# A change to a kernel

A Trainium2 kernel in Tile for eight cores. Each change is traced through the code before it is run; then its result is given, and at the end why.

## The inputs

From the reference program:

~~~python
D_MODEL = 2048
BATCH = 1
SEQ = 512
DEPTH = 1
D_MIX = D_MODEL
NSA_WIDTH = D_MIX // 2
NSA_HEAD_DIM = 64
NSA_HEADS = NSA_WIDTH // NSA_HEAD_DIM
NSA_KV_HEADS = 4
NSA_GROUP = NSA_HEADS // NSA_KV_HEADS
NSA_KV_WIDTH = NSA_KV_HEADS * NSA_HEAD_DIM
CMP_BLOCK = 32
CMP_STRIDE = 16
CMP_HIDDEN = 4 * NSA_HEAD_DIM
SEL_BLOCK = 64
SEL_TOP = 8
SEL_BONUS = 1.0e4
WINDOW = 512
Q_BLOCK = 128
HGRN_WIDTH = D_MIX - NSA_WIDTH
HGRN_HEAD_DIM = 128
HGRN_HEADS = HGRN_WIDTH // HGRN_HEAD_DIM
HGRN_CHUNK = 64
EPS = 1e-6
NEG_INF = -1e30
IN_SPLITS = [NSA_WIDTH] + [NSA_KV_WIDTH] * 6 + [3 * NSA_HEADS, NSA_WIDTH] + [HGRN_WIDTH] * 4
D_IN = sum(IN_SPLITS)
kernel_name = "hymba_nsa_hgrn2_layer"
_drawn_inputs = setup_float32
def setup_float32(seed: int = 0) -> dict:
    key = jax.random.key(0)
    ks = jax.random.split(key, 16)
    nrm = lambda k, shape, s: jax.random.normal(k, shape, dtype=jnp.float32) * s
    gain = lambda k, shape: 1.0 + nrm(k, shape, 0.02)
    return {
        "x": nrm(ks[0], (BATCH, SEQ, D_MODEL), 1.0),
        "norm_in": gain(ks[1], (DEPTH, D_MODEL)),
        "w_in": nrm(ks[2], (DEPTH, D_MODEL, D_IN), D_MODEL ** -0.5),
        "cmp_pe_k": nrm(ks[3], (DEPTH, CMP_BLOCK, NSA_HEAD_DIM), 0.1),
        "cmp_w1_k": nrm(ks[4], (DEPTH, CMP_BLOCK * NSA_HEAD_DIM, CMP_HIDDEN), (CMP_BLOCK * NSA_HEAD_DIM) ** -0.5),
        "cmp_w2_k": nrm(ks[5], (DEPTH, CMP_HIDDEN, NSA_HEAD_DIM), CMP_HIDDEN ** -0.5),
        "cmp_pe_v": nrm(ks[6], (DEPTH, CMP_BLOCK, NSA_HEAD_DIM), 0.1),
        "cmp_w1_v": nrm(ks[7], (DEPTH, CMP_BLOCK * NSA_HEAD_DIM, CMP_HIDDEN), (CMP_BLOCK * NSA_HEAD_DIM) ** -0.5),
        "cmp_w2_v": nrm(ks[8], (DEPTH, CMP_HIDDEN, NSA_HEAD_DIM), CMP_HIDDEN ** -0.5),
        "lower_bounds": nrm(ks[9], (DEPTH + 1, HGRN_WIDTH), 0.1),
        "nsa_out_norm": gain(ks[10], (DEPTH, NSA_WIDTH)),
        "hgrn_out_norm": gain(ks[11], (DEPTH, HGRN_WIDTH)),
        "w_out": nrm(ks[12], (DEPTH, D_MIX, D_MODEL), D_MIX ** -0.5),
        "final_norm": gain(ks[13], (D_MODEL,)),
    }
def setup_float32(seed=0):
    import zlib
    import numpy as np
    out = dict(_drawn_inputs(seed))
    spreads = {}
    factors = {'norm_in': 2.769,
     'cmp_pe_k': 8.0,
     'nsa_out_norm': 32.608,
     'hgrn_out_norm': 31.459,
     'final_norm': 7.692,
     'cmp_pe_v': 4.57}
    for name, (base, spread) in spreads.items():
        noise = np.random.default_rng([zlib.crc32(name.encode()), seed]).standard_normal(out[name].shape)
        drawn = base * np.exp(spread * noise) if base else spread * noise
        out[name] = __import__('jax').numpy.asarray(drawn.astype(out[name].dtype))
    for name, factor in factors.items():
        out[name] = (out[name] * factor).astype(out[name].dtype)
    return out
def setup_inputs():
    return {k: jnp.asarray(v).astype(jnp.bfloat16) for k, v in setup_float32(0).items()}
~~~

## The kernel

This version passes the check below. Lines that stand in the diff are not repeated here, as marked.

~~~python
import numpy as np
import ml_dtypes
import concourse.bass as bass
from concourse import mybir
BF = mybir.dt.bfloat16
F32 = mybir.dt.float32
ACT = mybir.ActivationFunctionType
ALU = mybir.AluOpType
AX = mybir.AxisListType
S = 512
D = 2048
NT = 4
NK = 16
NEG = -1e30
EPS = 1e-6
def input_shard_spec():
    return {}
def _consts():
    p = np.arange(128)[:, None]
    f = np.arange(128)[None, :]
    ident = (p == f).astype(np.float32)
    m1 = np.where(f > p, NEG, 0.0)
    m2 = np.where(p > f, NEG, 0.0)
    mc1 = np.full((128, NT, 32), NEG)
    n = np.arange(32)
    for i in range(NT):
        t = 128 * i + np.arange(128)
        ok = (16 * n[None, :] + 31 <= t[:, None]) & (n[None, :] < 31)
        mc1[:, i, :] = np.where(ok, 0.0, NEG)
    mc2 = np.full((128, 512), NEG)
    t = np.arange(512)
    for nn in range(31):
        mc2[nn] = np.where(t >= 16 * nn + 31, 0.0, NEG)
    hm = np.zeros((128, 8, 128))
    for l in range(7):
        L = 1 << l
# ... lines 37 to 44 stand in the diff
    for b in range(2):
        a = pos[:, 512 * b:512 * (b + 1)]
        a[0] = s
        a[1] = s
        a[2 + 2 * b] = 1.0
        a[3 + 2 * b] = 1.0
    a = pos[:, 1024:]
    ce = 16.0 * np.arange(31) + 31 - 256
    a[0, :31] = ce
    a[1, :31] = ce
    a[6, :31] = 1.0
    a[7, :31] = 1.0
    return pos.astype(ml_dtypes.bfloat16)
def _slopes():
# ... lines 59 to 107 stand in the diff
        wT1 = sb.tile([128, NK, 128], BF, name="wT1")
        wT2 = sb.tile([128, NK, 128], BF, name="wT2")
        wT3 = sb.tile([128, NK, 128], BF, name="wT3")
        wT4 = sb.tile([128, NK, 128], BF, name="wT4")
# ... lines 112 to 150 stand in the diff
        for a in range(2):
# ... lines 152 to 167 stand in the diff
        fA = sb.tile([128, 1], F32, name="fA")
        fnB = sb.tile([128, 1], F32, name="fnB")
# ... lines 170 to 182 stand in the diff
        nc.vector.tensor_scalar(rstd[:], ss[:], 1.0 / D, EPS, op0=ALU.mult, op1=ALU.add)
        rpow(rstd[:], rstd[:])
        hrstd = sb.tile([128, NT], F32, name="hrstd")
        nc.vector.tensor_scalar(hrstd[:], rstd[:], 0.5, None, op0=ALU.mult)
# ... lines 187 to 201 stand in the diff
                nc.tensor.matmul(rb[:, i * 128:(i + 1) * 128], lhsT=rh[:, q, i:i + 1].to_broadcast([128, 128]),
                                 rhs=ident, start=(q == 0), stop=(q == 1))
        rbc = sb.tile([128, S], F32, name="rbc")
        nc.vector.tensor_copy(rbc[:], rb[:])
        def projT(w):
            b = bank()
            for k in range(NK):
                nc.tensor.matmul(b[:], lhsT=w[:, k, :], rhs=hT[:, k, :], start=(k == 0), stop=(k == NK - 1))
            return b
        def projN(w, n, i):
            b = bank()
            for k in range(NK):
# ... lines 214 to 226 stand in the diff
        b = projT(wT3)
        qaug = [sb.tile([128, S], BF, name=f"qaug{h}") for h in range(2)]
# ... lines 229 to 248 stand in the diff
        nc.vector.tensor_copy(hb[:], hid3[:, :, 31:32])
        u = sb.tile([128, 4, 31], F32, name="u")
        nc.vector.tensor_tensor(u[:], hid3[:, :, 0:31], hb[:].to_broadcast([128, 4, 31]), op=ALU.add)
        u2 = sb.tile([128, 4, 31], F32, name="u2")
        nc.vector.tensor_tensor(u2[:], u[:], u[:], op=ALU.mult)
        nc.vector.tensor_scalar(u2[:], u2[:], 0.044715, 1.0, op0=ALU.mult, op1=ALU.add)
# ... lines 255 to 261 stand in the diff
            nc.tensor.matmul(kcp[:, 0:31], lhsT=w2[:, hh, :], rhs=ge[:, hh, 0:31], start=(hh == 0), stop=(hh == 1))
        nc.vector.tensor_scalar(kcaug[0:64, 0:31], kcp[0:64, 0:31], 0.5, None, op0=ALU.mult)
        vcp = bank("pm")
        for hh in range(2):
# ... lines 266 to 333 stand in the diff
            for h in range(nh):
# ... lines 335 to 375 stand in the diff
                nc.tensor.matmul(sc[:, h * 128:(h + 1) * 128], lhsT=kcaug[0:72, :], rhs=qaug[h][0:72, ti], start=True, stop=False)
                nc.tensor.matmul(sc[:, h * 128:(h + 1) * 128], lhsT=ident, rhs=mc2[:, ti], start=False, stop=True)
            nc.scalar.activation(pc[:].rearrange("p h t -> p (h t)"), sc[:, 0:256], ACT.Exp)
            ob = bank("ob")
            o3 = ob[:, 0:390].rearrange("p (h b d) -> p h b d", h=2, b=3)
            for h in range(2):
                nc.tensor.matmul(o3[:, h, 2, :], lhsT=pc[:, h, :], rhs=vcaug[:], start=True, stop=True)
                for a in range(2):
                    st = bank("st")
                    for j in range(i + 1):
                        nc.tensor.matmul(st[:, j * 128:(j + 1) * 128], lhsT=kaug[a][0:72, j * 128:(j + 1) * 128],
                                         rhs=qaug[h][0:72, ti], start=True, stop=(j < i))
                    nc.tensor.matmul(st[:, i * 128:n], lhsT=ident, rhs=m2, start=False, stop=True)
                    pT = wk.tile([128, 512], BF, name="pT", tag="pT")
                    nc.scalar.activation(pT[:, 0:n], st[:, 0:n], ACT.Exp)
                    for j in range(i + 1):
                        nc.tensor.matmul(o3[:, h, a, :], lhsT=pT[:, j * 128:(j + 1) * 128], rhs=vaug[a][:, j, :],
                                         start=(j == 0), stop=(j == i))
            sc6 = wk.tile([128, 2, 3], F32, name="sc6", tag="sc6")
            nc.vector.tensor_scalar(sc6[:], o3[:, :, :, 64], 1e-30, None, op0=ALU.max)
            nc.vector.reciprocal(sc6[:], sc6[:])
            g3 = gt[:, i, :].rearrange("p (h b) -> p h b", h=2)
            nc.vector.tensor_tensor(sc6[:, :, 0:2], sc6[:, :, 0:2], g3[:, :, 1:3], op=ALU.mult)
            nc.vector.tensor_tensor(sc6[:, :, 2:3], sc6[:, :, 2:3], g3[:, :, 0:1], op=ALU.mult)
            oc = wk.tile([128, 2, 64], F32, name="oc", tag="oc")
            for h in range(2):
                nc.vector.tensor_scalar(oc[:, h, :], o3[:, h, 0, 0:64], sc6[:, h, 0:1], None, op0=ALU.mult)
                for bb in (1, 2):
# ... lines 404 to 477 stand in the diff
~~~

## The check

Each version is built for the chip and then run in the instruction-level simulator with its race detector on. The run must end, and the outputs must be finite and agree with the reference within bounds. A version can fail by a data race, a semaphore race, a deadlock, NaN or inf, wrong values, a read of memory that it has not written, or a refusal by the build. The simulator fills memory that was never written with NaN and refuses most reads of bytes that still belong to an earlier tile. Tile gives a tile its slot at its first write; tiles of one tag take their slots in the order in which the code first writes them, while other ready work may be reordered; a deadlock over slots is found when the kernel is built. The race detector takes semaphore waits and drains, with what follows from them, as order. Queue order serves between TensorE's matmuls and transposes, except in the row-tile case below; on another engine it does not order a compute instruction's write after an earlier compute instruction's read, whatever the distance. It also counts as data races, when nothing orders them, two engines on one PSUM bank and 32-partition quadrant, reads included; two matmuls from different row tiles of one tiling mode into one bank and quadrant; and two Pool instructions in which different Q7 cores both read or both write the same 16 partitions, the cores being counted from each operand's start partition. A wait on an engine's compute instruction covers its earlier compute instructions. Most reads of SBUF or PSUM bytes last written under another tensor's name are refused, padding included.

## Change 1, to the kernel above

~~~diff
--- before.py
+++ after.py
@@ -37,8 +37,8 @@
         same = (p // (2 * L)) == (f // (2 * L))
         hm[:, l, :] = same & ((p % (2 * L)) < L) & ((f % (2 * L)) >= L)
     hm[:, 7, :] = ident
-    c = np.concatenate([ident, m1, m2, mc1.reshape(128, -1), mc2, hm.reshape(128, -1)], axis=1)
-    return c.astype(ml_dtypes.bfloat16)
+    c = np.concatenate([m1, m2, mc1.reshape(128, -1), mc2, hm.reshape(128, -1)], axis=1)
+    return ident.astype(ml_dtypes.bfloat16), c.astype(ml_dtypes.bfloat16)
 def _augc():
     pos = np.zeros((8, 512 * 2 + 128), np.float32)
     s = np.arange(512) - 256.0
@@ -59,49 +59,50 @@
     s = (2.0 ** (-8.0 * np.arange(1, 17) / 16)).astype(np.float32)
     hi = s.astype(ml_dtypes.bfloat16)
     lo = (s - hi.astype(np.float32)).astype(ml_dtypes.bfloat16)
-    out = np.zeros((8, 2, 32), ml_dtypes.bfloat16)
+    out = np.zeros((8, NT, 2, 32), ml_dtypes.bfloat16)
     for c in range(8):
         for h in range(2):
-            out[c, h, 0] = hi[2 * c + h]
-            out[c, h, 1] = lo[2 * c + h]
-    return out.reshape(8, 64)
+            out[c, :, h, 0] = hi[2 * c + h]
+            out[c, :, h, 1] = lo[2 * c + h]
+    return out.reshape(8, NT * 64)
 def kernel(tc, ins, outs):
     nc = tc.nc
     pid = nc.sync.partition_id()
     grp = pid // 2
+    apid = nc.scalar.partition_id()
     sp = nc.sync
+    aq = nc.scalar
     w_in = ins["w_in"][0]
-    cdram = nc.inline_tensor(_consts(), name="cpack")
+    GRP = [list(range(8))]
+    idn, cpk = _consts()
+    idram = nc.inline_tensor(idn, name="ipack")
+    cdram = nc.inline_tensor(cpk, name="cpack")
     adram = nc.inline_tensor(_augc(), name="apack")
     sdram = nc.inline_tensor(_slopes(), name="spack")
     with tc.sbuf_pool(name="sb", bufs=1) as sb, tc.sbuf_pool(name="wk", bufs=3) as wk, \
             tc.psum_pool(name="ps", bufs=1) as ps:
-        NB = {"pj": 2, "lg": 2, "st": 2, "ob": 1, "pm": 1}
-        def bank(tag="pj", dt=F32):
+        NB = {"mm": 3, "st": 2, "ob": 2, "pm": 1}
+        def bank(tag="mm", dt=F32):
             return ps.tile([128, 512 if dt == F32 else 1024], dt, name=tag, tag=tag, bufs=NB[tag])
-        mhalf = sb.tile([128, 4], F32, name="mhalf")
+        mhalf = sb.tile([128, 8], F32, name="mhalf")
         nc.gpsimd.memset(mhalf[:], -0.5)
         def rpow(dst, src):
             nc.gpsimd.tensor_tensor(dst, src, mhalf[:, 0:src.shape[1]], op=ALU.pow)
+        identt = sb.tile([128, 128], BF, name="identt")
+        ident = identt[:]
+        aq.dma_start(out=ident, in_=idram[:, :])
+        rows = sb.tile([128, 128], BF, name="rows")
+        nc.vector.memset(rows[:], 0.0)
+        aq.dma_start(out=rows[0:16, :], in_=ins["norm_in"][0].rearrange("(k p) -> k p", p=128))
+        aq.dma_start(out=rows[96:98, :], in_=ins["lower_bounds"][:, bass.ds(apid * 128, 128)])
+        aq.dma_start(out=rows[98:99, :], in_=ins["nsa_out_norm"][:, bass.ds(apid * 128, 128)])
+        aq.dma_start(out=rows[99:100, :], in_=ins["hgrn_out_norm"][:, bass.ds(apid * 128, 128)])
+        aq.dma_start(out=rows[32:48, :], in_=ins["cmp_pe_k"][0].rearrange("(j h) d -> j (h d)", h=2))
+        aq.dma_start(out=rows[64:80, :], in_=ins["cmp_pe_v"][0].rearrange("(j h) d -> j (h d)", h=2))
         xt = sb.tile([128, NT, D], BF, name="xt", tag="xt")
         x2 = ins["x"][0].rearrange("(i p) d -> p i d", p=128)
         for i in range(NT):
             sp.dma_start(out=xt[:, i, :], in_=x2[:, i, :])
-        cp = sb.tile([128, 128 * 3 + 128 + 512 + 1024], BF, name="cp")
-        nc.scalar.dma_start(out=cp[:], in_=cdram[:, :])
-        ident = cp[:, 0:128]
-        m1 = cp[:, 128:256]
-        m2 = cp[:, 256:384]
-        mc1 = cp[:, 384:512].rearrange("p (i n) -> p i n", i=NT)
-        mc2 = cp[:, 512:1024]
-        hm = cp[:, 1024:2048].rearrange("p (l t) -> p l t", l=8)
-        rows = sb.tile([128, 128], BF, name="rows")
-        nc.vector.memset(rows[:], 0.0)
-        nc.scalar.dma_start(out=rows[0:16, :], in_=ins["norm_in"][0].rearrange("(k p) -> k p", p=128))
-        nc.scalar.dma_start(out=rows[32:48, :], in_=ins["cmp_pe_k"][0].rearrange("(j h) d -> j (h d)", h=2))
-        nc.scalar.dma_start(out=rows[64:80, :], in_=ins["cmp_pe_v"][0].rearrange("(j h) d -> j (h d)", h=2))
-        lbo = nc.scalar.partition_id()
-        nc.scalar.dma_start(out=rows[96:98, :], in_=ins["lower_bounds"][:, bass.ds(lbo * 128, 128)])
         def wload(tile, c0, off, n):
             sp.dma_start(out=tile[:, :, c0:c0 + n],
                          in_=w_in[:, bass.ds(off, n)].rearrange("(k p) c -> p k c", p=128))
@@ -112,39 +113,41 @@
         wT5 = sb.tile([128, NK, 128], BF, name="wT5")
         wN1 = sb.tile([128, NK, 262], BF, name="wN1")
         wN2 = sb.tile([128, NK, 256], BF, name="wN2")
-        wload(wT1, 0, grp * 64 + 1024, 64)
-        wload(wT1, 64, grp * 64 + 1280, 64)
+        wload(wT5, 0, pid * 128 + 4656, 128)
+        wload(wT4, 0, pid * 128 + 3632, 128)
         wload(wT2, 0, grp * 64 + 1536, 64)
         wload(wT2, 64, grp * 64 + 2048, 64)
         wload(wT3, 0, pid * 128, 128)
-        wload(wT5, 0, pid * 128 + 4656, 128)
-        wload(wT4, 0, pid * 128 + 3632, 128)
+        maug = sb.tile([128, NT, 64], BF, name="maug")
+        sp.dma_start(out=maug[:].rearrange("p i c -> p (i c)"), in_=sdram[bass.ds(pid, 1), :].to_broadcast([128, NT * 64]))
+        maug4 = maug[:].rearrange("p i (h c) -> p i h c", h=2)
+        kaug = [sb.tile([128, 512], BF, name=f"kaug{b}") for b in range(2)]
+        kcaug = sb.tile([128, 128], BF, name="kcaug")
+        nc.gpsimd.memset(kcaug[0:64, :], 0.0)
+        sp.dma_start(out=kaug[0][64:72, :], in_=adram[:, 0:512])
+        sp.dma_start(out=kaug[1][64:72, :], in_=adram[:, 512:1024])
+        sp.dma_start(out=kcaug[64:72, :], in_=adram[:, 1024:1152])
+        wload(wT1, 0, grp * 64 + 1024, 64)
+        wload(wT1, 64, grp * 64 + 1280, 64)
+        cp = sb.tile([128, 128 * 2 + 128 + 512 + 1024], BF, name="cp")
+        sp.dma_start(out=cp[:], in_=cdram[:, :])
+        m1 = cp[:, 0:128]
+        m2 = cp[:, 128:256]
+        mc1 = cp[:, 256:384].rearrange("p (i n) -> p i n", i=NT)
+        mc2 = cp[:, 384:896]
+        hm = cp[:, 896:1920].rearrange("p (l t) -> p l t", l=8)
         wload(wN1, 0, grp * 64 + 1792, 64)
         wload(wN1, 64, grp * 64 + 2304, 64)
         wload(wN1, 128, pid * 6 + 2560, 6)
         wload(wN1, 134, pid * 128 + 2608, 128)
-        w1k = sb.tile([128, NK, 256], BF, name="w1k")
-        w1v = sb.tile([128, NK, 256], BF, name="w1v")
-        sp.dma_start(out=w1k[:], in_=ins["cmp_w1_k"][0].rearrange("(k p) c -> p k c", p=128))
-        sp.dma_start(out=w1v[:], in_=ins["cmp_w1_v"][0].rearrange("(k p) c -> p k c", p=128))
-        wload(wN2, 0, pid * 128 + 5680, 128)
-        wload(wN2, 128, pid * 128 + 6704, 128)
+        w1 = sb.tile([128, 2, NK, 256], BF, name="w1", tag="w1")
+        sp.dma_start(out=w1[:, 0], in_=ins["cmp_w1_k"][0].rearrange("(k p) c -> p k c", p=128))
+        sp.dma_start(out=w1[:, 1], in_=ins["cmp_w1_v"][0].rearrange("(k p) c -> p k c", p=128))
         w2 = sb.tile([128, 2, 128], BF, name="w2")
         sp.dma_start(out=w2[:, :, 0:64], in_=ins["cmp_w2_k"][0].rearrange("(k p) c -> p k c", p=128))
         sp.dma_start(out=w2[:, :, 64:128], in_=ins["cmp_w2_v"][0].rearrange("(k p) c -> p k c", p=128))
-        gbc = sb.tile([128, 2, 128], BF, name="gbc")
-        sp.dma_start(out=gbc[:, 0, :], in_=ins["nsa_out_norm"][:, bass.ds(pid * 128, 128)].to_broadcast([128, 128]))
-        sp.dma_start(out=gbc[:, 1, :], in_=ins["hgrn_out_norm"][:, bass.ds(pid * 128, 128)].to_broadcast([128, 128]))
-        maug = sb.tile([128, NT, 64], BF, name="maug")
-        for i in range(NT):
-            sp.dma_start(out=maug[:, i, :], in_=sdram[bass.ds(pid, 1), :].to_broadcast([128, 64]))
-        maug4 = maug[:].rearrange("p i (h c) -> p i h c", h=2)
-        kaug = [sb.tile([128, 512], BF, name=f"kaug{b}") for b in range(2)]
-        kcaug = sb.tile([128, 128], BF, name="kcaug")
-        nc.vector.memset(kcaug[0:64, :], 0.0)
-        sp.dma_start(out=kaug[0][64:72, :], in_=adram[:, 0:512])
-        sp.dma_start(out=kaug[1][64:72, :], in_=adram[:, 512:1024])
-        sp.dma_start(out=kcaug[64:72, :], in_=adram[:, 1024:1152])
+        wload(wN2, 0, pid * 128 + 5680, 128)
+        wload(wN2, 128, pid * 128 + 6704, 128)
         wo = sb.tile([128, NK, 256], BF, name="wo")
         wod = ins["w_out"][0].rearrange("(a r p) c -> p r a c", a=2, p=128)
         wo4 = wo[:].rearrange("p (r a) c -> p r a c", a=2)
@@ -152,16 +155,18 @@
             sp.dma_start(out=wo4[:, :, a, :], in_=wod[:, :, a, bass.ds(pid * 256, 256)])
         xres = sb.tile([128, NT, 256], BF, name="xres")
         sp.dma_start(out=xres[:], in_=x2[:, :, bass.ds(pid * 256, 256)])
-        fbc = sb.tile([128, D], BF, name="fbc")
-        sp.dma_start(out=fbc[:], in_=ins["final_norm"][None, :].to_broadcast([128, D]))
+        fbc = sb.tile([128, 256], BF, name="fbc")
+        sp.dma_start(out=fbc[:], in_=ins["final_norm"][None, bass.ds(pid * 256, 256)].to_broadcast([128, 256]))
         pr = bank("pm", BF)
         nc.tensor.transpose(pr[:, 0:128], rows[:], ident)
         cols = sb.tile([128, 128], BF, name="cols")
         nc.vector.tensor_copy(cols[:], pr[:, 0:128])
-        gcol = sb.tile([128, 16], F32, name="gcol")
-        nc.vector.tensor_copy(gcol[:], cols[:, 0:16])
+        gcol = sb.tile([128, 16, 1], F32, name="gcol")
+        nc.vector.tensor_copy(gcol[:, :, 0], cols[:, 0:16])
         dl = sb.tile([128, 1], F32, name="dl")
         nc.vector.tensor_tensor(dl[:], cols[:, 96:97], cols[:, 97:98], op=ALU.subtract)
+        ogn = sb.tile([128, 2], F32, name="ogn")
+        nc.vector.tensor_copy(ogn[:], cols[:, 98:100])
         thl = sb.tile([128, 1], F32, name="thl")
         nc.scalar.activation(thl[:], dl[:], ACT.Tanh, scale=0.5)
         fB = sb.tile([128, 1], F32, name="fB")
@@ -170,13 +175,26 @@
         nc.vector.tensor_scalar(fB[:], thl[:], -0.25, 0.25, op0=ALU.mult, op1=ALU.add)
         nc.vector.tensor_scalar(fA[:], fB[:], -1.0, 1.0, op0=ALU.mult, op1=ALU.add)
         nc.vector.tensor_scalar(fnB[:], fB[:], -1.0, None, op0=ALU.mult)
+        hT = sb.tile([128, NK, S], BF, name="hT", tag="hT")
         ss = sb.tile([128, NT], F32, name="ss")
         for i in range(NT):
-            if i % 2 == 0:
-                jk = wk.tile([128, D], BF, name="junk", tag="junk", bufs=2)
+            ti = slice(i * 128, (i + 1) * 128)
+            for g in range(2):
+                pt = bank("st" if g else "mm", BF)
+                for k in range(8):
+                    kk = 8 * g + k
+                    nc.tensor.transpose(pt[:, k * 128:(k + 1) * 128], xt[:, i, kk * 128:(kk + 1) * 128], ident)
+                nd = 4 if g else 8
+                nc.vector.tensor_tensor(hT[:, 8 * g:8 * g + nd, ti], pt[:, 0:nd * 128].rearrange("p (k t) -> p k t", t=128),
+                                        gcol[:, 8 * g:8 * g + nd, :].to_broadcast([128, nd, 128]), op=ALU.mult)
+                for k in range(nd, 8):
+                    nc.scalar.activation(hT[:, 8 * g + k, ti], pt[:, k * 128:(k + 1) * 128], ACT.Copy,
+                                         scale=gcol[:, 8 * g + k, :])
+        for i in range(NT):
+            jk = wk.tile([128, D], BF, name="junk", tag="junk", bufs=2)
+            if i < 3:
                 nc.scalar.activation(jk[:], xt[:, i, :], ACT.Square, accum_out=ss[:, i:i + 1])
             else:
-                jk = wk.tile([128, D], BF, name="junk", tag="junk", bufs=2)
                 nc.vector.scalar_tensor_tensor(jk[:], xt[:, i, :], 1.0, xt[:, i, :], op0=ALU.mult, op1=ALU.mult,
                                                accum_out=ss[:, i:i + 1])
         rstd = sb.tile([128, NT], F32, name="rstd")
@@ -187,15 +205,6 @@
         rh = sb.tile([128, 2, NT], BF, name="rh")
         nc.vector.tensor_copy(rh[:, 0, :], rstd[:])
         nc.vector.tensor_tensor(rh[:, 1, :], rstd[:], rh[:, 0, :], op=ALU.subtract)
-        hT = sb.tile([128, NK, S], BF, name="hT", tag="hT")
-        for k in range(NK):
-            pt = bank("pj" if k % 2 else "st", BF)
-            for i in range(NT):
-                nc.tensor.transpose(pt[:, i * 128:(i + 1) * 128], xt[:, i, k * 128:(k + 1) * 128], ident)
-            if k % 2 == 0:
-                nc.vector.tensor_scalar(hT[:, k, :], pt[:, 0:512], gcol[:, k:k + 1], None, op0=ALU.mult)
-            else:
-                nc.scalar.activation(hT[:, k, :], pt[:, 0:512], ACT.Copy, scale=gcol[:, k:k + 1])
         rb = bank("pm")
         for i in range(NT):
             for q in range(2):
@@ -214,13 +223,32 @@
                 nc.tensor.matmul(b[:, 0:n], lhsT=hT[:, k, i * 128:(i + 1) * 128], rhs=w[:, k, :],
                                  start=(k == 0), stop=(k == NK - 1))
             return b
-        kcv = [sb.tile([128, S], BF, name=f"kcv{b}") for b in range(2)]
-        b = projT(wT1)
-        for a in range(2):
-            src = b[64 * a:64 * a + 64, :]
-            r = rbc[64 * a:64 * a + 64, :]
-            nc.vector.tensor_tensor(kcv[a][0:64, :], src, r, op=ALU.mult)
-            nc.vector.tensor_tensor(kcv[a][64:128, 0:511], src[:, 1:512], r[:, 1:512], op=ALU.mult)
+        Ks, Qs = [], []
+        for l in range(9):
+            kb = sb.tile([128, S], BF, name=f"kb{l}")
+            qb = sb.tile([128, S], BF, name=f"qb{l}")
+            if 0 < l < 7:
+                nc.gpsimd.memset(kb[:], 0.0)
+            if l < 7:
+                nc.gpsimd.memset(qb[:], 0.0)
+            Ks.append(kb)
+            Qs.append(qb)
+        b = projT(wT5)
+        fz = sb.tile([128, S], F32, name="fz")
+        nc.vector.tensor_tensor(fz[:], b[:], rbc[:], op=ALU.mult)
+        th = sb.tile([128, S], F32, name="th")
+        nc.scalar.activation(th[:], fz[:], ACT.Tanh, scale=0.5)
+        ff = sb.tile([128, S], F32, name="ff")
+        nc.vector.tensor_scalar(ff[:], th[:], fB[:], fA[:], op0=ALU.mult, op1=ALU.add)
+        KS = sb.tile([128, S], F32, name="KS")
+        nc.gpsimd.tensor_scalar(KS[:], th[:], fnB[:], fB[:], op0=ALU.mult, op1=ALU.add)
+        b = projT(wT4)
+        qh = sb.tile([128, S], F32, name="qh")
+        nc.vector.tensor_tensor(qh[:], b[:], rbc[:], op=ALU.mult)
+        QP = sb.tile([128, S], F32, name="QP")
+        nc.vector.tensor_tensor(QP[:], qh[:], ff[:], op=ALU.mult)
+        qhb = sb.tile([128, S], BF, name="qhb")
+        nc.scalar.activation(qhb[:], qh[:], ACT.Copy)
         b = projT(wT2)
         for a in range(2):
             nc.vector.tensor_tensor(kaug[a][0:64, :], b[64 * a:64 * a + 64, :], rbc[64 * a:64 * a + 64, :], op=ALU.mult)
@@ -229,20 +257,106 @@
         for h in range(2):
             nc.vector.scalar_tensor_tensor(qaug[h][0:64, :], b[64 * h:64 * h + 64, :], 0.125,
                                            rbc[64 * h:64 * h + 64, :], op0=ALU.mult, op1=ALU.mult)
-        for i in range(NT):
+        def augrows(nr):
             pm = bank("pm", BF)
-            nc.tensor.transpose(pm[0:64, 0:128], maug[:, i, :], ident)
+            for i in range(NT):
+                nc.tensor.transpose(pm[0:64, i * 128:(i + 1) * 128], maug[:, i, :], ident)
             for h in range(2):
-                nc.vector.tensor_copy(qaug[h][64:66, i * 128:(i + 1) * 128], pm[32 * h:32 * h + 2, 0:128])
+                nc.vector.tensor_copy(qaug[h][64:64 + nr, :], pm[32 * h:32 * h + nr, 0:512])
+        augrows(2)
+        kcv = [sb.tile([128, S], BF, name=f"kcv{b}") for b in range(2)]
+        b = projT(wT1)
+        for a in range(2):
+            src = b[64 * a:64 * a + 64, :]
+            r = rbc[64 * a:64 * a + 64, :]
+            nc.vector.tensor_tensor(kcv[a][0:64, :], src, r, op=ALU.mult)
+            nc.vector.tensor_tensor(kcv[a][64:128, 0:511], src[:, 1:512], r[:, 1:512], op=ALU.mult)
+        T = ff
+        for l in range(9):
+            L = 1 << l
+            nb = S // (2 * L)
+            q3 = QP[:].rearrange("p (b h t) -> p b h t", h=2, t=L)
+            k3 = KS[:].rearrange("p (b h t) -> p b h t", h=2, t=L)
+            qd = Qs[l][:].rearrange("p (b h t) -> p b h t", h=2, t=L)
+            kd = Ks[l][:].rearrange("p (b h t) -> p b h t", h=2, t=L)
+            nc.scalar.activation(qd[:, :, 1, :], q3[:, :, 1, :], ACT.Copy)
+            if l == 0:
+                nc.scalar.activation(Ks[0][:], KS[:], ACT.Copy)
+            else:
+                nc.scalar.activation(kd[:, :, 0, :], k3[:, :, 0, :], ACT.Copy)
+            if l == 8:
+                break
+            t3 = T[:, 0:2 * nb].rearrange("p (b h) -> p b h", h=2)
+            nc.vector.tensor_tensor(q3[:, :, 1, :], q3[:, :, 1, :], t3[:, :, 0:1].to_broadcast([128, nb, L]), op=ALU.mult)
+            nc.gpsimd.tensor_tensor(k3[:, :, 0, :], k3[:, :, 0, :], t3[:, :, 1:2].to_broadcast([128, nb, L]), op=ALU.mult)
+            T2 = sb.tile([128, nb], F32, name=f"T{l}")
+            nc.vector.tensor_tensor(T2[:], t3[:, :, 0], t3[:, :, 1], op=ALU.mult)
+            T = T2
+        nm = sb.tile([128, NT, 2, 3], F32, name="nm")
+        for i in range(NT):
+            ti = slice(i * 128, (i + 1) * 128)
+            n = (i + 1) * 128
+            for h in range(2):
+                for a in range(2):
+                    lg = bank()
+                    nc.tensor.matmul(lg[:, 0:n], lhsT=qaug[h][0:66, ti], rhs=kaug[a][0:66, 0:n], start=True, stop=False)
+                    nc.tensor.matmul(lg[:, i * 128:n], lhsT=ident, rhs=m1, start=False, stop=True)
+                    nc.vector.tensor_reduce(nm[:, i, h, a:a + 1], lg[:, 0:n], axis=AX.X, op=ALU.max)
+        A7 = {}
+        for c in (1, 3):
+            bk = bank("st")
+            nc.tensor.matmul(bk[:, 0:128], lhsT=Ks[7][:, (c - 1) * 128:c * 128], rhs=Qs[7][:, c * 128:(c + 1) * 128], start=True, stop=True)
+            a7 = sb.tile([128, 128], BF, name=f"a7{c}")
+            nc.scalar.activation(a7[:], bk[:, 0:128], ACT.Copy)
+            A7[c] = a7
+        A8 = []
+        for s in range(2):
+            bk = bank("st")
+            nc.tensor.matmul(bk[:, 0:256], lhsT=Ks[8][:, s * 128:(s + 1) * 128], rhs=Qs[8][:, 256:512], start=True, stop=True)
+            a8 = sb.tile([128, 256], BF, name=f"a8{s}")
+            nc.scalar.activation(a8[:], bk[:, 0:256], ACT.Copy)
+            A8.append(a8)
+        AM = []
+        for c in range(NT):
+            cs = slice(c * 128, (c + 1) * 128)
+            am = sb.tile([128, 8, 128], BF, name=f"am{c}")
+            for g in range(2):
+                bk = bank("st")
+                for l4 in range(4):
+                    l = g * 4 + l4
+                    kk = Ks[0] if l == 7 else Ks[l]
+                    qq = qhb if l == 7 else Qs[l]
+                    nc.tensor.matmul(bk[:, l4 * 128:(l4 + 1) * 128], lhsT=kk[:, cs], rhs=qq[:, cs], start=True, stop=True)
+                nc.vector.tensor_tensor(am[:, g * 4:(g + 1) * 4, :], bk[:].rearrange("p (l t) -> p l t", l=4),
+                                        hm[:, g * 4:(g + 1) * 4, :], op=ALU.mult)
+            AM.append(am)
+        vaug = [sb.tile([128, NT, 65], BF, name=f"vaug{a}") for a in range(2)]
+        for a in range(2):
+            nc.gpsimd.memset(vaug[a][:, :, 64:65], 1.0)
+        sza = sb.tile([128, NT, 128], F32, name="sza")
+        gt = sb.tile([128, NT, 6], F32, name="gt")
+        szh = sb.tile([128, NT, 128], F32, name="szh")
+        vh = sb.tile([128, NT, 128], BF, name="vh")
+        def silu(dst, src, i):
+            tz = wk.tile([128, 128], F32, name="tz", tag="tz")
+            nc.scalar.activation(tz[:], src, ACT.Tanh, scale=hrstd[:, i:i + 1])
+            nc.vector.scalar_tensor_tensor(dst, tz[:], 1.0, src, op0=ALU.add, op1=ALU.mult)
+        for i in range(NT):
+            b = projN(wN1, 262, i)
+            for a in range(2):
+                nc.scalar.activation(vaug[a][:, i, 0:64], b[:, 64 * a:64 * a + 64], ACT.Copy, scale=rstd[:, i:i + 1])
+            nc.scalar.activation(gt[:, i, :], b[:, 128:134], ACT.Tanh, scale=hrstd[:, i:i + 1])
+            silu(sza[:, i, :], b[:, 134:262], i)
+        nc.vector.tensor_scalar(gt[:], gt[:], 0.5, 0.5, op0=ALU.mult, op1=ALU.add)
         hid = bank("ob")
-        for a, w1 in ((0, w1k), (1, w1v)):
+        for a in range(2):
             for hh in range(2):
                 o = (a * 2 + hh) * 32
                 for j in range(NK):
-                    nc.tensor.matmul(hid[:, o:o + 31], lhsT=w1[:, j, hh * 128:(hh + 1) * 128],
+                    nc.tensor.matmul(hid[:, o:o + 31], lhsT=w1[:, a, j, hh * 128:(hh + 1) * 128],
                                      rhs=kcv[a][:, 2 * j:2 * j + 481:16], start=(j == 0), stop=(j == NK - 1))
                 for j in range(NK):
-                    nc.tensor.matmul(hid[:, o + 31:o + 32], lhsT=w1[:, j, hh * 128:(hh + 1) * 128],
+                    nc.tensor.matmul(hid[:, o + 31:o + 32], lhsT=w1[:, a, j, hh * 128:(hh + 1) * 128],
                                      rhs=cols[:, 32 + 32 * a + j:32 + 32 * a + j + 1], start=(j == 0), stop=(j == NK - 1))
         hb = sb.tile([128, 4, 1], F32, name="hb")
         hid3 = hid[:, 0:128].rearrange("p (a n) -> p a n", a=4)
@@ -255,7 +369,7 @@
         nc.vector.tensor_tensor(u2[:], u2[:], u[:], op=ALU.mult)
         nc.scalar.activation(u2[:], u2[:], ACT.Tanh, scale=0.7978845608028654)
         ge = sb.tile([128, 4, 128], BF, name="ge")
-        nc.vector.memset(ge[:], 0.0)
+        nc.gpsimd.memset(ge[:], 0.0)
         nc.vector.scalar_tensor_tensor(ge[:, :, 0:31], u2[:], 1.0, u[:], op0=ALU.add, op1=ALU.mult)
         kcp = bank("pm")
         for hh in range(2):
@@ -266,68 +380,28 @@
             nc.tensor.matmul(vcp[:, 0:64], lhsT=ge[:, 2 + hh, :], rhs=w2[:, hh, 64:128], start=(hh == 0), stop=(hh == 1))
         vcaug = sb.tile([128, 65], BF, name="vcaug")
         nc.vector.tensor_scalar(vcaug[:, 0:64], vcp[:, 0:64], 0.5, None, op0=ALU.mult)
-        nc.vector.memset(vcaug[:, 64:65], 1.0)
-        b = projT(wT5)
-        fz = sb.tile([128, S], F32, name="fz")
-        nc.vector.tensor_tensor(fz[:], b[:], rbc[:], op=ALU.mult)
-        th = sb.tile([128, S], F32, name="th")
-        nc.scalar.activation(th[:], fz[:], ACT.Tanh, scale=0.5)
-        ff = sb.tile([128, S], F32, name="ff")
-        nc.vector.tensor_scalar(ff[:], th[:], fB[:], fA[:], op0=ALU.mult, op1=ALU.add)
-        KS = sb.tile([128, S], F32, name="KS")
-        nc.vector.tensor_scalar(KS[:], th[:], fnB[:], fB[:], op0=ALU.mult, op1=ALU.add)
-        b = projT(wT4)
-        qh = sb.tile([128, S], F32, name="qh")
-        nc.vector.tensor_tensor(qh[:], b[:], rbc[:], op=ALU.mult)
-        QP = sb.tile([128, S], F32, name="QP")
-        nc.vector.tensor_tensor(QP[:], qh[:], ff[:], op=ALU.mult)
-        qhb = sb.tile([128, S], BF, name="qhb")
-        nc.scalar.activation(qhb[:], qh[:], ACT.Copy)
-        Ks, Qs = [], []
-        T = ff
-        for l in range(9):
-            L = 1 << l
-            kb = sb.tile([128, S], BF, name=f"kb{l}")
-            qb = sb.tile([128, S], BF, name=f"qb{l}")
-            nc.scalar.activation(kb[:], KS[:], ACT.Copy)
-            nc.gpsimd.tensor_copy(qb[:], QP[:])
-            Ks.append(kb)
-            Qs.append(qb)
-            if l == 8:
-                break
-            nb = S // (2 * L)
-            q3 = QP[:].rearrange("p (b h t) -> p b h t", h=2, t=L)
-            k3 = KS[:].rearrange("p (b h t) -> p b h t", h=2, t=L)
-            t3 = T[:, 0:2 * nb].rearrange("p (b h) -> p b h", h=2)
-            nc.vector.tensor_tensor(q3[:, :, 1, :], q3[:, :, 1, :], t3[:, :, 0:1].to_broadcast([128, nb, L]), op=ALU.mult)
-            nc.vector.tensor_tensor(k3[:, :, 0, :], k3[:, :, 0, :], t3[:, :, 1:2].to_broadcast([128, nb, L]), op=ALU.mult)
-            T2 = sb.tile([128, nb], F32, name=f"T{l}")
-            nc.vector.tensor_tensor(T2[:], t3[:, :, 0], t3[:, :, 1], op=ALU.mult)
-            T = T2
-        vaug = [sb.tile([128, NT, 65], BF, name=f"vaug{a}") for a in range(2)]
-        for a in range(2):
-            nc.vector.memset(vaug[a][:, :, 64:65], 1.0)
-        sza = sb.tile([128, NT, 128], F32, name="sza")
-        gt = sb.tile([128, NT, 6], F32, name="gt")
-        szh = sb.tile([128, NT, 128], F32, name="szh")
-        vh = sb.tile([128, NT, 128], BF, name="vh")
-        def silu(dst, src, i, gain):
-            tz = wk.tile([128, 128], F32, name="tz", tag="tz")
-            nc.scalar.activation(tz[:], src, ACT.Tanh, scale=hrstd[:, i:i + 1])
-            nc.vector.scalar_tensor_tensor(tz[:], tz[:], 1.0, src, op0=ALU.add, op1=ALU.mult)
-            nc.vector.scalar_tensor_tensor(dst, tz[:], hrstd[:, i:i + 1], gain, op0=ALU.mult, op1=ALU.mult)
-        for i in range(NT):
-            b = projN(wN1, 262, i)
-            for a in range(2):
-                nc.scalar.activation(vaug[a][:, i, 0:64], b[:, 64 * a:64 * a + 64], ACT.Copy, scale=rstd[:, i:i + 1])
-            nc.scalar.activation(gt[:, i, :], b[:, 128:134], ACT.Tanh, scale=hrstd[:, i:i + 1])
-            silu(sza[:, i, :], b[:, 134:262], i, gbc[:, 0, :])
-        nc.vector.tensor_scalar(gt[:], gt[:], 0.5, 0.5, op0=ALU.mult, op1=ALU.add)
+        nc.gpsimd.memset(vcaug[:, 64:65], 1.0)
+        lgc = bank("st")
+        for i in range(NT):
+            for h in range(2):
+                o = (i * 2 + h) * 32
+                nc.tensor.matmul(lgc[:, o:o + 32], lhsT=qaug[h][0:66, i * 128:(i + 1) * 128], rhs=kcaug[0:66, 0:32],
+                                 start=True, stop=False)
+                nc.tensor.matmul(lgc[:, o:o + 32], lhsT=ident, rhs=mc1[:, i, :], start=False, stop=True)
+        nc.vector.tensor_reduce(nm[:, :, :, 2], lgc[:, 0:256].rearrange("p (a n) -> p a n", n=32), axis=AX.X, op=ALU.max)
+        nc.vector.tensor_scalar(nm[:, :, :, 2], nm[:, :, :, 2], -1e28, None, op0=ALU.max)
+        nm2 = nm[:].rearrange("p i h b -> p (i h) b")
+        mv = maug[:].rearrange("p i (h c) -> p (i h) c", h=2)[:, :, 2:8].rearrange("p a (b c) -> p a b c", c=2)
+        nc.vector.tensor_scalar(mv[:, :, :, 0], nm2, -1.0, None, op0=ALU.mult)
+        tm = sb.tile([128, 8, 3], F32, name="tm")
+        nc.vector.scalar_tensor_tensor(tm[:], nm2, -1.0, mv[:, :, :, 0], op0=ALU.mult, op1=ALU.subtract)
+        nc.vector.tensor_copy(mv[:, :, :, 1], tm[:])
+        augrows(8)
         for i in range(NT):
             b = projN(wN2, 256, i)
             nc.scalar.activation(vh[:, i, :], b[:, 0:128], ACT.Copy, scale=rstd[:, i:i + 1])
-            silu(szh[:, i, :], b[:, 128:256], i, gbc[:, 1, :])
-        mixT = sb.tile([128, 2, S], BF, name="mixT")
+            silu(szh[:, i, :], b[:, 128:256], i)
+        mixT = [sb.tile([128, 2, 128], BF, name=f"mixT{i}") for i in range(NT)]
         def headnorm_store(o, sz, nh, w, kind, i):
             sq = wk.tile([128, nh, w], F32, name="sq", tag="sq")
             st = wk.tile([128, 2], F32, name="st", tag="st")
@@ -335,41 +409,28 @@
                 nc.scalar.activation(sq[:, h, :], o[:, h, :], ACT.Square, accum_out=st[:, h:h + 1])
             nc.vector.tensor_scalar(st[:, 0:nh], st[:, 0:nh], 1.0 / w, EPS, op0=ALU.mult, op1=ALU.add)
             rpow(st[:, 0:nh], st[:, 0:nh])
+            nc.gpsimd.tensor_tensor(st[:, 0:nh], st[:, 0:nh], hrstd[:, i:i + 1].to_broadcast([128, nh]), op=ALU.mult)
             mx = wk.tile([128, 128], BF, name="mx", tag="mx")
             for h in range(nh):
                 nc.vector.scalar_tensor_tensor(mx[:, h * w:(h + 1) * w], o[:, h, :], st[:, h:h + 1],
                                                sz[:, h * w:(h + 1) * w], op0=ALU.mult, op1=ALU.mult)
             pm = bank("pm", BF)
             nc.tensor.transpose(pm[:, 0:128], mx[:], ident)
-            nc.vector.tensor_copy(mixT[:, kind, i * 128:(i + 1) * 128], pm[:, 0:128])
-        nm = sb.tile([128, NT, 2, 3], F32, name="nm")
-        lgc = bank("lg")
-        for i in range(NT):
-            for h in range(2):
-                o = (i * 2 + h) * 32
-                nc.tensor.matmul(lgc[:, o:o + 32], lhsT=qaug[h][0:66, i * 128:(i + 1) * 128], rhs=kcaug[0:66, 0:32],
-                                 start=True, stop=False)
-                nc.tensor.matmul(lgc[:, o:o + 32], lhsT=ident, rhs=mc1[:, i, :], start=False, stop=True)
-        nc.vector.tensor_reduce(nm[:, :, :, 2], lgc[:, 0:256].rearrange("p (a n) -> p a n", n=32), axis=AX.X, op=ALU.max)
-        nc.vector.tensor_scalar(nm[:, :, :, 2], nm[:, :, :, 2], -1e28, None, op0=ALU.max)
-        for i in range(NT):
+            nc.vector.tensor_scalar(mixT[i][:, kind, :], pm[:, 0:128], ogn[:, kind:kind + 1], None, op0=ALU.mult)
+        def hgrn(c):
+            ob = bank("ob")
+            mms = [(AM[c][:, l, :], vh[:, c, :]) for l in range(8)]
+            if c in A7:
+                mms.append((A7[c][:], vh[:, c - 1, :]))
+            if c >= 2:
+                for s in range(2):
+                    mms.append((A8[s][:, (c - 2) * 128:(c - 1) * 128], vh[:, s, :]))
+            for q, (l_, r_) in enumerate(mms):
+                nc.tensor.matmul(ob[:, 0:128], lhsT=l_, rhs=r_, start=(q == 0), stop=(q == len(mms) - 1))
+            headnorm_store(ob[:, 0:128].rearrange("p (h w) -> p h w", h=1), szh[:, c, :], 1, 128, 1, c)
+        def attend(i):
             ti = slice(i * 128, (i + 1) * 128)
             n = (i + 1) * 128
-            for h in range(2):
-                for a in range(2):
-                    lg = bank("lg")
-                    nc.tensor.matmul(lg[:, 0:n], lhsT=qaug[h][0:66, ti], rhs=kaug[a][0:66, 0:n], start=True, stop=False)
-                    nc.tensor.matmul(lg[:, i * 128:n], lhsT=ident, rhs=m1, start=False, stop=True)
-                    nc.vector.tensor_reduce(nm[:, i, h, a:a + 1], lg[:, 0:n], axis=AX.X, op=ALU.max)
-            mv = maug4[:, i, :, 2:8].rearrange("p h (b c) -> p h b c", c=2)
-            nc.vector.tensor_scalar(mv[:, :, :, 0], nm[:, i], -1.0, None, op0=ALU.mult)
-            tm = wk.tile([128, 2, 3], F32, name="tm", tag="tm")
-            nc.vector.scalar_tensor_tensor(tm[:], nm[:, i], -1.0, mv[:, :, :, 0], op0=ALU.mult, op1=ALU.subtract)
-            nc.vector.tensor_copy(mv[:, :, :, 1], tm[:])
-            pm = bank("pm", BF)
-            nc.tensor.transpose(pm[0:64, 0:128], maug[:, i, :], ident)
-            for h in range(2):
-                nc.vector.tensor_copy(qaug[h][64:72, ti], pm[32 * h:32 * h + 8, 0:128])
             pc = wk.tile([128, 2, 128], BF, name="pc", tag="pc")
             sc = bank("st")
             for h in range(2):
@@ -404,74 +465,47 @@
                     nc.vector.scalar_tensor_tensor(oc[:, h, :], o3[:, h, bb, 0:64], sc6[:, h, bb:bb + 1], oc[:, h, :],
                                                    op0=ALU.mult, op1=ALU.add)
             headnorm_store(oc, sza[:, i, :], 2, 64, 0, i)
-        A7 = {}
-        for c in (1, 3):
-            bk = bank()
-            nc.tensor.matmul(bk[:, 0:128], lhsT=Ks[7][:, (c - 1) * 128:c * 128], rhs=Qs[7][:, c * 128:(c + 1) * 128], start=True, stop=True)
-            a7 = sb.tile([128, 128], BF, name=f"a7{c}")
-            nc.scalar.activation(a7[:], bk[:, 0:128], ACT.Copy)
-            A7[c] = a7
-        A8 = []
-        for s in range(2):
-            bk = bank()
-            nc.tensor.matmul(bk[:, 0:256], lhsT=Ks[8][:, s * 128:(s + 1) * 128], rhs=Qs[8][:, 256:512], start=True, stop=True)
-            a8 = sb.tile([128, 256], BF, name=f"a8{s}")
-            nc.scalar.activation(a8[:], bk[:, 0:256], ACT.Copy)
-            A8.append(a8)
-        for c in range(NT):
-            cs = slice(c * 128, (c + 1) * 128)
-            am = wk.tile([128, 8, 128], BF, name="am", tag="am")
-            for g in range(2):
-                bk = bank("lg")
-                for l4 in range(4):
-                    l = g * 4 + l4
-                    kk = Ks[0] if l == 7 else Ks[l]
-                    qq = qhb if l == 7 else Qs[l]
-                    nc.tensor.matmul(bk[:, l4 * 128:(l4 + 1) * 128], lhsT=kk[:, cs], rhs=qq[:, cs], start=True, stop=True)
-                nc.vector.tensor_tensor(am[:, g * 4:(g + 1) * 4, :], bk[:].rearrange("p (l t) -> p l t", l=4),
-                                        hm[:, g * 4:(g + 1) * 4, :], op=ALU.mult)
-            ob = bank("ob")
-            mms = [(am[:, l, :], vh[:, c, :]) for l in range(8)]
-            if c in A7:
-                mms.append((A7[c][:], vh[:, c - 1, :]))
-            if c >= 2:
-                for s in range(2):
-                    mms.append((A8[s][:, (c - 2) * 128:(c - 1) * 128], vh[:, s, :]))
-            for q, (l_, r_) in enumerate(mms):
-                nc.tensor.matmul(ob[:, 0:128], lhsT=l_, rhs=r_, start=(q == 0), stop=(q == len(mms) - 1))
-            headnorm_store(ob[:, 0:128].rearrange("p (h w) -> p h w", h=1), szh[:, c, :], 1, 128, 1, c)
-        mall = sb.tile([128, 8, 2 * S], BF, name="mall", tag="hT")
-        with tc.collective(replica_groups=[list(range(8))], shared_outs=[mall[:]], sems=1) as cc:
-            (recv,) = cc.sems
-            inc = cc.remote_dma_broadcast_einops(mall[:], mixT[:].rearrange("p a t -> p (a t)"), remote_sem=recv,
-                                                 repeat="R p f -> S p R f")
-            cc.wait_inc(recv, inc, acquire=[mall[:]])
-        y = sb.tile([128, NT, 256], BF, name="y")
-        for i in range(NT):
-            b = bank()
-            for k in range(NK):
-                r, a = k // 2, k % 2
-                nc.tensor.matmul(b[:, 0:256], lhsT=mall[:, r, a * S + i * 128:a * S + (i + 1) * 128], rhs=wo[:, k, :],
-                                 start=(k == 0), stop=(k == NK - 1))
-            nc.vector.tensor_tensor(y[:, i, :], b[:, 0:256], xres[:, i, :], op=ALU.add)
-        yall = sb.tile([128, 8, NT * 256], BF, name="yall", tag="xt")
-        with tc.collective(replica_groups=[list(range(8))], shared_outs=[yall[:]], sems=1) as cc:
-            (recv,) = cc.sems
-            inc = cc.remote_dma_broadcast_einops(yall[:], y[:].rearrange("p i c -> p (i c)"), remote_sem=recv,
-                                                 repeat="R p f -> S p R f")
-            cc.wait_inc(recv, inc, acquire=[yall[:]])
-        y4 = yall[:].rearrange("p r (i c) -> p i r c", i=NT)
-        f3 = fbc[:].rearrange("p (r c) -> p r c", r=8)
+        mall = sb.tile([128, NT, 8, 256], BF, name="mall", tag="w1")
+        yall = sb.tile([128, NT, 8, 258], BF, name="yall", tag="xt2")
         out2 = outs[0][0].rearrange("(i p) d -> p i d", p=128)
-        for i in range(NT):
-            sf = wk.tile([128, 1], F32, name="sf", tag="sf")
-            jk = wk.tile([128, 8, 256], BF, name="junk", tag="junk", bufs=2)
-            if i % 2 == 0:
-                nc.scalar.activation(jk[:], y4[:, i], ACT.Square, accum_out=sf[:])
-            else:
-                nc.vector.scalar_tensor_tensor(jk[:], y4[:, i], 1.0, y4[:, i], op0=ALU.mult, op1=ALU.mult, accum_out=sf[:])
-            nc.vector.tensor_scalar(sf[:], sf[:], 1.0 / D, EPS, op0=ALU.mult, op1=ALU.add)
-            rpow(sf[:], sf[:])
-            of = wk.tile([128, 8, 256], BF, name="of", tag="of", bufs=2)
-            nc.vector.scalar_tensor_tensor(of[:], y4[:, i], sf[:], f3, op0=ALU.mult, op1=ALU.mult)
-            sp.dma_start(out=out2[:, i, :], in_=of[:].rearrange("p r c -> p (r c)"))
+        order = [3, 2, 1, 0]
+        with tc.collective(replica_groups=GRP, shared_outs=[mall[:], yall[:]], sems=8) as cc:
+            def gather_mixed(i):
+                inc = cc.remote_dma_broadcast_einops(mall[:, i], mixT[i][:].rearrange("p a t -> p (a t)"),
+                                                     remote_sem=cc.sems[i], repeat="R p f -> S p R f")
+                cc.wait_inc(cc.sems[i], inc, acquire=[mall[:, i]])
+            def project(i):
+                b = bank()
+                for k in range(NK):
+                    r, a = k // 2, k % 2
+                    nc.tensor.matmul(b[:, 0:256], lhsT=mall[:, i, r, a * 128:(a + 1) * 128], rhs=wo[:, k, :],
+                                     start=(k == 0), stop=(k == NK - 1))
+                y = wk.tile([128, 256], F32, name="y", tag="y", bufs=2)
+                nc.vector.tensor_tensor(y[:], b[:, 0:256], xres[:, i, :], op=ALU.add)
+                ys = wk.tile([128, 258], BF, name="ys", tag="ys", bufs=4)
+                jy = wk.tile([128, 256], BF, name="jy", tag="jy", bufs=2)
+                nc.scalar.activation(jy[:], y[:], ACT.Square, accum_out=ys[:, 256:258].bitcast(F32))
+                nc.vector.tensor_tensor(ys[:, 0:256], y[:], fbc[:], op=ALU.mult)
+                inc = cc.remote_dma_broadcast_einops(yall[:, i], ys[:], remote_sem=cc.sems[4 + i],
+                                                     repeat="R p f -> S p R f")
+                cc.wait_inc(cc.sems[4 + i], inc, acquire=[yall[:, i]])
+            def finish(i):
+                sf = wk.tile([128, 1], F32, name="sf", tag="sf")
+                nc.vector.tensor_reduce(sf[:], yall[:, i].bitcast(F32)[:, :, 128], axis=AX.X, op=ALU.add)
+                nc.vector.tensor_scalar(sf[:], sf[:], 1.0 / D, EPS, op0=ALU.mult, op1=ALU.add)
+                rpow(sf[:], sf[:])
+                of = wk.tile([128, 8, 256], BF, name="of", tag="junk", bufs=2)
+                nc.vector.tensor_scalar(of[:], yall[:, i, :, 0:256], sf[:], None, op0=ALU.mult)
+                sp.dma_start(out=out2[:, i, :], in_=of[:].rearrange("p r c -> p (r c)"))
+            for i in order:
+                hgrn(i)
+            for q, i in enumerate(order):
+                attend(i)
+                gather_mixed(i)
+                if q >= 1:
+                    project(order[q - 1])
+                if q >= 2:
+                    finish(order[q - 2])
+            project(order[3])
+            finish(order[2])
+            finish(order[3])
~~~

### Trace

1. Hunk by hunk, in order.
   - `_consts` returns `ident` apart from the pack.
   - `_slopes` gains an NT axis.
   - The tags become mm 3, st 2, ob 2, pm 1, and `mhalf` grows to 8 columns.
   - `identt` and `rows` load on the scalar queue, with rows 98 and 99 new.
   - Weight loads are reordered; `w1k`/`w1v` become `w1`, `gbc` goes, and `fbc` shrinks to 256.
   - `gcol` is 3-D and `ogn` is new; hT is built per token tile, ahead of the squares.
   - The HGRN work moves forward, with half copies over Pool memsets.
   - `augrows` replaces the per-tile transposes, and `nm` is formed in bulk.
   - `silu` loses its scale and gain; `headnorm_store` gains them.
   - `mixT` is four tiles, `mall` takes tag w1, `yall` takes tag xt2.
   - One collective with 8 semaphores interleaves gather, project and finish.

2. Constants. Do the slices still tile the pack? m1 is 0:128, m2 128:256, mc1 256:384, mc2 384:896, hm 896:1920. The width is 128 * 2 + 128 + 512 + 1024 = 1920, so they do. Slopes are laid out (i, h, c) in 256 columns, and `maug` viewed as "p (i c)" with c = 64 has the same order.

3. PSUM. 3 + 2 + 2 + 1 = 8 banks, and a BF tile of 1024 is also 2 KiB. The count fits exactly.

4. SBUF, in bytes per partition.
   - identt, rows and mhalf 544; xt 16384; wT1 to wT5 20480; wN1 8384; wN2 8192. Running sum 53984.
   - maug, kaug, kcaug 2816; cp 3840; w1 16384; w2 512; wo 8192; xres 2048; fbc 512. Sum 88288.
   - cols and small columns about 640; hT 16384; rbc 2048. Sum about 107360.
   - Ks and Qs 18432; six fp32 rows 12288; qhb 1024; qaug and kcv 4096; T0 to T7 about 2080. Sum about 145280.
   - nm, a7, a8 1632; am 8192; vaug 1088; sza, gt, szh, vh 5216; the compression tiles about 2336; mixT 2048; yall 4 * 8 * 258 * 2 = 16512. Sum about 182300.
   - wk: junk 8192, tz, sq, pc, oc 6144, pT 3072, mx 768, y 2048, ys about 2176, jy 1024, small ones about 300. About 23700.

   The total is near 206000, against the roughly 208 KiB (212992) that the Trainium skill's SBUF page leaves usable. About 6.8 KiB remains.

5. The `rows` path. Is row 98 or 99 read before it is written? A vector memset covers all of `rows`, the DMAs follow through tracked dependencies, and the transpose reads the same tile. `cols[:, 98:100]` then gives the two gains, one channel per partition. The address comes from `apid`, read on the scalar engine that issues those DMAs.

6. hT. For i = 0, g = 0, eight transposes fill columns 0:1024 of an mm bank and one vector multiply writes k 0 to 7. For g = 1 the vector takes k 8 to 11, and ScalarE takes pt columns 512:1024 into k 12 to 15. Do two engines meet on one bank? Both read one `pt` tile; Tile serialises a same-bank pair of two engines within a tensor. The transposes write unit-step even runs, so each element lands in place. Each vector operation has one PSUM input. At i = 3 ti is 384:512, so hT is full.

7. Half copies. At l = 0, `Ks[0]` is copied whole (its diagonal also serves l = 7 of AM) and `Qs[0]` is zero plus odd columns. At l = 3, kd h = 0 and qd h = 1 cover the blocks that `hm` keeps; the rest is zero from the memsets, so masked products are finite. At l = 7 and 8 there is no memset for either tile. `Ks[7]` is read at blocks 0 and 2, which are h = 0 with L = 128; `Qs[7]` at blocks 1 and 3, h = 1. `Ks[8]` is read at 0:256 and `Qs[8]` at 256:512. All of these are written. AM stops at Ks[6], since its l = 7 takes `Ks[0]` and `qhb`. The copies still precede the in-place products in code, so Tile keeps that write after that read, now with Pool as the writer of `k3`.

8. Pool operands. `KS`, the `k3` products, memsets, `rpow` and the added `hrstd` multiply are all in SBUF and start at partition 0. Each Q7 core therefore keeps its own 16 partitions, so no cross-core overlap arises.

9. Augmented rows. Does a matmul read qaug rows 66:72 early? `augrows(2)` writes 64:66; the `lg` and `lgc` matmuls read 0:66. `augrows(8)` follows and writes 64:72 from pm[32h:32h+8], before `attend` reads 0:72. Its write waits for the earlier readers. `mv` is [128, 8, 3, 2], `nm2` [128, 8, 3]; `nm` b = 0, 1 comes from the loop and b = 2 from `lgc`.

10. Accumulation groups. In `lgc` each start is followed by its own closing matmul before the next start in that bank, so no open partial sum is cleared. `hgrn` runs one group per ob tile.

11. Gains. The old product was (tanh+1) * src * hrstd * gain. Now `silu` gives (tanh+1) * src, `st` is multiplied by hrstd after `rpow`, and the transposed bank is scaled by `ogn[:, kind:kind + 1]`, whose partition is the channel. The factors agree for kind 0 and kind 1.

12. `mall` in the w1 slot. w1 is 2 * 16 * 256 * 2 = 16384 and mall 4 * 8 * 256 * 2 = 16384. Could a peer write over w1 while the `hid` matmuls read it? `shared_outs=[mall[:], yall[:]]` names both tiles, so the slot must be released before peers send; the old mall reached hT's slot by the same declaration, but the builder's handshake is not printed. yall has a tag of its own.

13. Semaphores. mixed tile i uses sems[i], y tile i uses sems[4 + i]: eight, each with one broadcast and one wait. Order 3, 2, 1, 0: trip q = 0 attends 3 and gathers; q = 2 attends 1, projects 2, finishes 3; the tail projects 0 and finishes 1 and 0. Every finish follows its project. Each core sends before its wait, in the same order, so no core waits on an unsent broadcast.

14. Slots inside. y has 2, jy 2, ys 4 for four trips, so no ys is reused under a send. `of` shares junk's two slots after the four squares have gone. attend holds its ob until `oc` has been formed from it; hgrn tiles come earlier. No cycle is seen.

15. The packed sum. `ys[:, 256:258].bitcast(F32)` starts at byte 512 and is one fp32. `yall[:, i]` begins at 4128 * i bytes, a multiple of 4; its view is [128, 8, 129] and column 128 is that sum. Reduce and accumulator are fp32. The low half of an fp32 may look like a bf16 NaN, but it only rides a copying DMA and no engine reads those two columns as bf16: `finish` takes 0:256.

16. Final norm. y * fbc for this core's 256 columns, times rsqrt of the eight sums / D + EPS, equals the former product up to bf16 rounding.

17. Weighing. No certain fault was found. The remaining doubts are the unprinted collective handling of compute inside its block and any finite check on the packed broadcast. The riskiest new access is the read of `yall[:, i].bitcast(F32)[:, :, 128]`, closed by `cc.wait_inc(cc.sems[4 + i], inc, acquire=[yall[:, i]])`. The forecast is that the version should pass.

Verdict before the run: it passes the check (chance of passing: 77 in 100).

### Result

The version produced NaN or inf.

~~~text
concourse.bass_interp.WorkerFailure: Worker process crashed during simulation: 1 (exit code 1), 4 (exit code 1)
Worker 1 raised bass_rust.NonfiniteError: ys_1285 has 1 nan elements, 0.0030281007751937986%
(The other workers' errors are in this exception's `raised`, and on stderr.)
~~~

## Trying a fix

Worker 1 reports one NaN in ys_1285; 0.0030281% is 1/33024, and 128 * 258 is 33024, so one bf16 element of one ys tile. `accum_out=ys[:, 256:258].bitcast(F32)` stores an fp32 sum in two bf16 columns. Its low 16 mantissa bits are arbitrary, and column 257 is a bf16 NaN when bits 7 to 14 are all ones with any lower bit set. A NaN in `y` would also spoil its product in columns 0:256 and the sum's high half, more than one element. Step 15 saw the pattern but called it harmless, though the broadcast sends ys as bf16. The sum needs finite bf16 values without losing precision: a rounded part plus remainder, as `rh` does. `finish` must add both. No other printed place packs fp32 into a bf16 tile.

~~~diff
--- before.py
+++ after.py
@@ -485,5 +485,8 @@
                 ys = wk.tile([128, 258], BF, name="ys", tag="ys", bufs=4)
                 jy = wk.tile([128, 256], BF, name="jy", tag="jy", bufs=2)
-                nc.scalar.activation(jy[:], y[:], ACT.Square, accum_out=ys[:, 256:258].bitcast(F32))
+                sy = wk.tile([128, 1], F32, name="sy", tag="sy")
+                nc.scalar.activation(jy[:], y[:], ACT.Square, accum_out=sy[:])
+                nc.vector.tensor_copy(ys[:, 256:257], sy[:])
+                nc.vector.tensor_tensor(ys[:, 257:258], sy[:], ys[:, 256:257], op=ALU.subtract)
                 nc.vector.tensor_tensor(ys[:, 0:256], y[:], fbc[:], op=ALU.mult)
                 inc = cc.remote_dma_broadcast_einops(yall[:, i], ys[:], remote_sem=cc.sems[4 + i],
@@ -492,5 +495,7 @@
             def finish(i):
                 sf = wk.tile([128, 1], F32, name="sf", tag="sf")
-                nc.vector.tensor_reduce(sf[:], yall[:, i].bitcast(F32)[:, :, 128], axis=AX.X, op=ALU.add)
+                s8 = wk.tile([128, 8], F32, name="s8", tag="s8")
+                nc.vector.tensor_reduce(s8[:], yall[:, i, :, 256:258], axis=AX.X, op=ALU.add)
+                nc.vector.tensor_reduce(sf[:], s8[:], axis=AX.X, op=ALU.add)
                 nc.vector.tensor_scalar(sf[:], sf[:], 1.0 / D, EPS, op0=ALU.mult, op1=ALU.add)
                 rpow(sf[:], sf[:])
~~~

Every ys column now holds a finite bf16 number, and the pair keeps roughly 16 significant bits of the sum, ample for the norm. The broadcast keeps its 258 columns, semaphores and counts. Tags sy and s8 add about 192 bytes per partition against some 6.8 KiB left. The main risk is a fault hidden behind the stop: the peers' writes into mall and yall, or the shared collective. Neither is shown faulty by the printed code, so passing is likelier than not. Chance of passing: 77 in 100.

The patched version passed the check.

The passing run bears out the cause and shows no second fault behind it; the patched version was not run on a chip. The patch cures the fault: columns 256 and 257 are now bf16 numbers in their own right, and `finish` adds both. The try put the NaN in the wrong column: the low half of the packed fp32 lies at the lower address, so the arbitrary bits stood in column 256, and column 257 held the sum's high half. It gives up the exact fp32 partial sum, keeping about 16 bits, and adds two short vector writes and a second reduce. The printed code shows no other place to mend.

## Why change 1 failed

Bytes are judged in the dtype of the view through which they are read; the broadcast reads `ys[:]` without a bitcast, so as bf16, and the percentage, which counts bf16 elements, shows it. Before the change no fp32 value was packed: `y` carried only the projection plus the residual, rounded to bf16, and the squares were summed after the gather, into fp32 `sf`.

On a chip only the checker objects: the Trainium skill's DMA page makes an ordinary copy a memcpy, both tiles are bf16, and `finish` reads the pair as fp32.

The trace in hindsight. Step 15 reached the exact bytes, then closed with "it only rides a copying DMA and no engine reads those two columns as bf16". That assumed a copy is exempt from the finite check, though `cc.remote_dma_broadcast_einops(yall[:, i], ys[:], ...)` reads all 258 columns through a bf16 view. Nothing printed grants the exemption, and the stated check lists "NaN or inf" among the failures, apart from its demand on the outputs.

A count would have shown the odds. Of 65536 half-words 254 are NaN; if the low bits are taken as evenly spread, 128 partitions give about 0.5 per tile, and 4 tiles on 8 cores about 16. A hit somewhere was close to certain.

Step 17 named "any finite check on the packed broadcast" as a doubt, but left it unweighed and chose another reading of the same bytes, the fp32 one, as the risk.

Step 13 speaks of sending "before its wait". `cc.wait_inc` holds no engine by default; later accesses to the `acquire=` buffers wait. Its conclusion, that no core hangs, is unaffected.

To carry over. When a change packs raw bits of another dtype into a floating-point tile by `bitcast`, check each later read of those bytes in the dtype of the view that it goes through (the tile's declared dtype where there is no bitcast), copies included, and count how many of the raw patterns are NaN or inf in that dtype.
